# A change to a kernel

A Trainium2 kernel in Tile. Each change is traced through the code before it is run; then its result is given, and at the end why.

## The inputs

From the reference program:

~~~python
D_MODEL = 1024
BATCH = 1
SEQ = 2048
DEPTH = 2
HEAD_DIM = 64
N_HEADS = D_MODEL // HEAD_DIM
MEM_LEN = 256
MEM_HEADS = 4
SB_HEADS = (N_HEADS - MEM_HEADS) // 2
DIFF_HEADS = (N_HEADS - MEM_HEADS) // 2
DIFF_QK_DIM = HEAD_DIM // 2
DIFF_V_DIM = 2 * DIFF_QK_DIM
SWA_Q_HEADS = N_HEADS - MEM_HEADS
SWA_KV_HEADS = SWA_Q_HEADS // 4
SWA_GROUP = SWA_Q_HEADS // SWA_KV_HEADS
WINDOW = 128
BLOCK = 128
ROPE_THETA = 500000.0
ROPE_FRACTION = 4
MIX_WIDTH = N_HEADS * HEAD_DIM
DEEPNORM_ALPHA = (2 * DEPTH) ** 0.25
DEEPNORM_BETA = (8 * DEPTH) ** -0.25
LN_EPS = 1e-5
NEG_BIG = -1e30
N_EVEN = (DEPTH + 1) // 2
N_ODD = DEPTH // 2
EVEN_WIDTHS = (SB_HEADS * HEAD_DIM, SB_HEADS * HEAD_DIM, SB_HEADS * HEAD_DIM,
               DIFF_HEADS * 2 * DIFF_QK_DIM, DIFF_HEADS * 2 * DIFF_QK_DIM, DIFF_HEADS * DIFF_V_DIM,
               MEM_HEADS * HEAD_DIM, MIX_WIDTH)
EVEN_VALUE_SLOTS = (2, 5)
ODD_VALUE_SLOTS = (2,)
EVEN_IN = sum(EVEN_WIDTHS)
ODD_IN = sum(ODD_WIDTHS)
def setup_inputs(seed: int = 0) -> dict:
    key = jax.random.key(seed)
    ks = jax.random.split(key, 16)
    def nrm(k, shape, std):
        return std * jax.random.normal(k, shape, jnp.float32)
    fan = D_MODEL ** -0.5
    x = nrm(ks[0], (BATCH, SEQ, D_MODEL), 1.0)
    mem = nrm(ks[1], (BATCH, MEM_LEN, D_MODEL), 1.0)
    offsets = jax.random.randint(ks[2], (BATCH, 1), 0, 4096, dtype=jnp.int32)
    positions = offsets + jnp.arange(SEQ, dtype=jnp.int32)[None, :]
    memkv_scale = jnp.concatenate([jnp.ones((MEM_HEADS * HEAD_DIM,), jnp.float32),
                                   jnp.full((MEM_HEADS * HEAD_DIM,), DEEPNORM_BETA, jnp.float32)])
    out_std = MIX_WIDTH ** -0.5 * DEEPNORM_BETA
    return {
        'x': x,
        'mem': mem,
        'positions': positions,
        'w_in_even': nrm(ks[3], (N_EVEN, D_MODEL, EVEN_IN), fan) * _col_scale(EVEN_WIDTHS, EVEN_VALUE_SLOTS),
        'w_memkv_even': nrm(ks[4], (N_EVEN, D_MODEL, 2 * MEM_HEADS * HEAD_DIM), fan) * memkv_scale,
        'diff_lambda_even': nrm(ks[5], (N_EVEN, 4, DIFF_QK_DIM), 0.1),
        'diff_subln_even': 1.0 + nrm(ks[6], (N_EVEN, DIFF_V_DIM), 0.02),
        'w_out_even': nrm(ks[7], (N_EVEN, MIX_WIDTH, D_MODEL), out_std),
        'ln_g_even': 1.0 + nrm(ks[8], (N_EVEN, D_MODEL), 0.02),
        'ln_b_even': nrm(ks[9], (N_EVEN, D_MODEL), 0.02),
        'w_in_odd': nrm(ks[10], (N_ODD, D_MODEL, ODD_IN), fan) * _col_scale(ODD_WIDTHS, ODD_VALUE_SLOTS),
        'w_memkv_odd': nrm(ks[11], (N_ODD, D_MODEL, 2 * MEM_HEADS * HEAD_DIM), fan) * memkv_scale,
        'sinks_odd': nrm(ks[12], (N_ODD, SWA_Q_HEADS), 0.5),
        'w_out_odd': nrm(ks[13], (N_ODD, MIX_WIDTH, D_MODEL), out_std),
        'ln_g_odd': 1.0 + nrm(ks[14], (N_ODD, D_MODEL), 0.02),
        'ln_b_odd': nrm(ks[15], (N_ODD, D_MODEL), 0.02),
    }
def setup_inputs(seed=0):
    import zlib
    import numpy as np
    out = dict(_drawn_inputs(seed))
    spreads = {}
    factors = {'mem': 7.758,
     'w_memkv_even': 8.0,
     'diff_lambda_even': 8.0,
     'diff_subln_even': 8.0,
     'ln_g_even': 3.0,
     'ln_b_even': 2.848,
     'w_memkv_odd': 8.0,
     'sinks_odd': 64.0,
     'w_out_odd': 3.693,
     'ln_g_odd': 8.247,
     'ln_b_odd': 8.228}
    for name, (base, spread) in spreads.items():
        noise = np.random.default_rng([zlib.crc32(name.encode()), seed]).standard_normal(out[name].shape)
        drawn = base * np.exp(spread * noise) if base else spread * noise
        out[name] = jnp.asarray(drawn.astype(out[name].dtype))
    for name, factor in factors.items():
        out[name] = (out[name] * factor).astype(out[name].dtype)
    return out
~~~

## The kernel

This version passes the check below. Parts that the changes do not touch are left out, as marked.

~~~python
import math
from contextlib import ExitStack, contextmanager
import concourse.bass as bass
import concourse.tile as tile
from concourse import mybir
F32 = mybir.dt.float32
F32R = mybir.dt.float32r
BF16 = mybir.dt.bfloat16
I32 = mybir.dt.int32
AF = mybir.ActivationFunctionType
ALU = mybir.AluOpType
AX = mybir.AxisListType
S = 2048
D = 1024
P = 128
NB = S // P
TC = 512
NT = S // TC
NEG = -1e30
ALPHA = 4.0 ** 0.25
# ... lines 21 to 42 left out
class PinnedCore:
    def __init__(self, nc, tc, engines=("tensor", "vector", "scalar", "gpsimd")):
        for e in ("sync", "tensor", "vector", "scalar", "gpsimd"):
            setattr(self, e, Pinned(getattr(nc, e), tc) if e in engines else getattr(nc, e))
class Net:
    def __init__(self, ctx, tc, ins, out):
# ... lines 49 to 52 left out
        self.sb = ctx.enter_context(tc.tile_pool(name="sb", bufs=1))
        self.dr = ctx.enter_context(tc.tile_pool(name="dr", bufs=1, space=bass.MemoryType.DRAM))
        self.n = 0
        self.turns = {}
    def nm(self, base):
        self.n += 1
        return f"{base}_{self.n}"
    @contextmanager
    def phase(self, bufs, banks):
        old = getattr(self, "state", None)
        with ExitStack() as ctx:
# ... lines 64 to 71 stand in the diff
        width = {"big": 2048, "wo": 1024, "row": 2176, "ks": 2048, "ex": 2048,  "w": 1024, "rx": 1024, "gb": 1024, "kv": 2048, "cs": 1024, "vg": 1024}.get(tag, 512)
        n, pool = self.state[0][tag]
        return pool.tile([P, width] if shape is None else shape, dt, tag=tag, bufs=n, name=self.nm(tag))
    def psum(self, tag, shape=None):
        n, pool = self.state[1][tag]
        return pool.tile([P, 512] if shape is None else shape, F32, tag=tag, bufs=n, name=self.nm("ps" + tag))
    def tiny(self, w=8, dt=F32, tag="tiny", bufs=12):
        return self.sb.tile([P, w], dt, tag=tag, bufs=bufs, name=self.nm(tag))
    def dma(self, out, in_):
        out, in_ = (x.bitcast(F32) if x.dtype == F32R else x for x in (out, in_))
        self.nc.sync.dma_start(out, in_)
    def turn(self, key, pattern):
        k = self.turns.get(key, 0)
        self.turns[key] = k + 1
        return pattern[k % len(pattern)]
    def evac(self, out, in_, pattern="AV"):
        if self.turn(pattern, pattern) == "A":
            self.nc.scalar.copy(out, in_)
        else:
            self.nc.vector.tensor_copy(out, in_)
    def consts(self):
        nc, sb = self.nc, self.sb
        self.ident = sb.tile([P, P], F32, name="ident")
        self.dma(self.ident, self.i["consts"][0])
        self.identb = sb.tile([P, P], BF16, name="identb")
        nc.vector.tensor_copy(self.identb, self.ident)
        self.m_strict = sb.tile([P, P], BF16, name="m_strict")
        self.m_band = sb.tile([P, 2 * P], BF16, name="m_band")
        for k, dst in ((1, self.m_strict), (2, self.m_band[:, :P]), (3, self.m_band[:, P:])):
            t = self.t("c2")
# ... lines 102 to 111 left out
        nc.vector.tensor_copy(self.fold, self.ident[:, :64])
        nc.vector.tensor_add(self.fold, self.fold, self.ident[:, 64:])
        self.mhalf = sb.tile([P, 8], F32, name="mhalf")
        nc.vector.memset(self.mhalf, -0.5)
        dl = self.t("c2")
        self.dma(dl[:, :128], self.i["dl"].partition_broadcast(P))
        pr = self.t("c2")[:, :64]
# ... lines 119 to 122 left out
        ex = self.tiny(2)
        nc.scalar.activation(ex, sm, AF.Exp)
        self.nlam = sb.tile([P, 1], F32, name="nlam")
        nc.vector.tensor_sub(self.nlam, ex[:, 1:2], ex[:, 0:1])
# ... lines 127 to 132 left out
        self.sink = sb.tile([P, 12], F32, name="sink")
        self.dma(self.sink, self.i["sinks"].partition_broadcast(P))
    def rope_tables(self, k, sink):
        nc = self.nc
        for t in range(NT):
            posi = self.t("c2", I32)
# ... lines 139 to 151 left out
    def wtile(self, src):
        nc = self.nc
        raw = self.t("w")
        self.dma(raw, src)
        hi = self.t("w", F32R)
        lo = self.t("w", F32R)
# ... lines 158 to 160 left out
    def split(self, raw, tag):
        nc = self.nc
        hi, lo = self.t(tag, F32R), self.t(tag, F32R)
        nc.scalar.copy(hi, raw)
        nc.vector.tensor_sub(lo, raw, hi.bitcast(F32))
        return hi, lo
    def load_x(self, then):
        nc = self.nc
        self.xs = []
        for t in range(NT):
            row = []
            for h in range(2):
                hi, lo = self.t("big", F32R), self.t("big", F32R)
                n = 1024 if t or h else 512
                for c in range(0, 2048, n):
                    raw = self.t("w")[:, :n]
# ... lines 177 to 183 left out
    def xpart(self, t, c, k, sl=slice(0, 512)):
# ... lines 185 to 187 left out
        ps = self.psum("mm")
# ... lines 189 to 194 left out
    def spill_parts(self, ps, dst, t, scale=None):
        nc = self.nc
        hi = self.t("c2", F32R)
        lo = self.t("c2", F32R)
# ... lines 199 to 206 left out
    def rope(self, ps, cs, sn, shuf, t):
        nc = self.nc
        sl = slice(t * TC, (t + 1) * TC)
# ... lines 210 to 217 left out
    def layer1_proj(self):
        nc, dr = self.nc, self.dr
        W = self.i["we"]
# ... lines 221 to 230 left out
        self.om = dr.tile([2, P, S], F32, name="om")
        self.v1 = dr.tile([NB, P, 768], F32, name="v1")
        self.silu = [dr.tile([P, S], F32, name=f"silu{f}") for f in range(6)]
        self.m1 = dr.tile([8, P, S], F32, name="m1")
        self.mq = dr.tile([2, NT, P, 2, TC], F32R, name="mq")
# ... lines 236 to 241 left out
        next(kvs)
        rows = [18, 19, 1, 4, 2, 5]
        for t in range(NT):
            for w, dst in zip(ws, (self.sbq[0], self.sbk[0])):
                self.spill_parts(self.proj_t(w, t), dst, t)
            if t == 2:
                nxt = self.wtile(W[rows[0]])
            if t == 3:
                next(kvs)
        for k, dst in enumerate((0, 1, self.sbq[1], self.sbk[1], self.sbq[2], self.sbk[2])):
            w = nxt
            for t in range(NT):
                ps = self.proj_t(w, t)
                if k < 2:
                    q = self.t("c2")
                    nc.scalar.mul(q, ps, 0.125)
                    for hh in range(2):
                        qs = self.t("c2", F32R)
                        self.qstack_head(qs, q, hh)
                        self.dma(self.mq[dst, t, :, hh], qs)
                    next(tables)
                else:
                    self.spill_parts(ps, dst, t)
                    next(side)
                if t == 1:
                    nxt = self.wtile(W[rows[k + 1]]) if k < 5 else self.vtile(0)
                if t == 2 and k > 1 or t % 2 and k < 2 and k + t < 4:
                    next(kvs)
            if k == 1:
                side = self.memory(*self.mkv)
                kvs = self.memkv(self.i["wmo"], mem, False)
                next(kvs)
# ... lines 274 to 276 left out
        for _ in side:
            pass
        self.nc = plain
        self.ropes = [[self.t("w") for _ in range(2)] for _ in range(2)]
# ... lines 281 to 284 left out
        for p in range(3):
            for base, dst in ((9, self.dfq), (12, self.dfk)):
                w = nxt
                for t in range(NT):
                    if t == 2:
                        nxt = self.wtile(W[12 + p if base == 9 else 10 + p]) if base == 9 or p < 2 else None
                    r = self.rope(self.proj_t(w, t), *self.ropes[t // 2], SHUF_D, t % 2)
                    hi = self.t("c2", F32R)
                    lo = self.t("c2", F32R)
                    nc.scalar.copy(hi, r)
# ... lines 295 to 302 stand in the diff
            def store(t, ab, ang):
                nc.scalar.activation(ang, ang, AF.Sin)
                nc.scalar.activation(ab, ab, AF.Sin, bias=self.halfpi, scale=-1.0)
                self.dma(dst[0, :, t * TC:(t + 1) * TC], ab)
                self.dma(dst[1, :, t * TC:(t + 1) * TC], ang)
            return store
        yield from self.rope_tables(0, sink(self.rope1))
        yield from self.rope_tables(1, sink(self.rope2))
    def vtile(self, g):
        wv = []
        for c in range(0, 8, 4):
            raw, hi, lo = self.t("w", F32, [P, 4, 256]), self.t("w", F32R, [P, 4, 256]), self.t("w", F32R, [P, 4, 256])
            self.dma(raw, self.i["wv"][g, :, c:c + 4, :])
            self.nc.scalar.copy(hi, raw)
            self.nc.gpsimd.tensor_sub(lo, raw, hi.bitcast(F32))
            wv.append((hi, lo))
        return wv
    def values(self, g, ws, side):
        nc = self.nc
        wv = ws[0]
        for b in range(NB):
            ps = self.psum("mm")
            k = 0
            for c in range(8):
                for x_, w_ in ((0, 0), (0, 1), (1, 0)):
                    lhs = self.xpart(b // 4, c, x_, slice((b % 4) * P, (b % 4 + 1) * P))
                    nc.tensor.matmul(ps[:, :256], lhs, wv[c // 4][w_][:, c % 4, :], start=(k == 0), stop=(k == 23))
                    k += 1
            v = self.t("c2")
            self.evac(v[:, :256], ps[:, :256])
            self.dma(self.v1[b, :, 256 * g:256 * g + 256], v[:, :256])
            if b % 3 == 2:
                next(side, None)
            if b == 8:
                ws[0] = self.vtile(g + 1) if g < 2 else self.wtile(self.i["we"][9])
    def dup_parts(self, hi, lo, src, hh):
        nc = self.nc
        me, ot = slice(64 * hh, 64 * hh + 64), slice(64 - 64 * hh, 128 - 64 * hh)
        nc.scalar.copy(hi[me], src[me])
        nc.vector.tensor_sub(lo[me], src[me], hi[me].bitcast(F32))
        nc.scalar.copy(hi[ot], hi[me].bitcast(F32))
        nc.vector.tensor_copy(lo[ot], lo[me].bitcast(F32))
    def load_mem(self):
        mem = [self.t("w", F32, [P, 4, 256]) for _ in range(2)]
# ... lines 347 to 349 left out
    def memkv(self, W, mem, keep):
# ... lines 351 to 353 left out
        def load(f):
            w = self.t("w", F32, [P, 8, P])
            self.dma(w, W[f].rearrange("p (c f) -> p c f", c=8))
            return w
        nxt = load(0)
        for f in range(4):
            yield
            w, nxt = nxt, load(f + 1) if f < 3 else None
            if f < 2:
                ps = self.psum("mm")
# ... lines 364 to 366 left out
                for hh in range(2):
                    h_ = m[:, hh] if keep else self.t("c2", F32R, [P, 2, 256])
# ... lines 369 to 382 left out
    def tblocks(self, blocks, pattern="AV"):
        ps = self.psum("tp")
# ... lines 385 to 390 left out
    def softmax_pair(self, z, e, n0, sink=False):
# ... lines 392 to 420 left out
    def load_qstack(self, src, t):
        qs = self.t("qs", F32R, [P, 2, 2, 512])
# ... lines 423 to 428 left out
    def stick_breaking(self):
        nc = self.nc
        for p in range(3):
            if p == 0:
                qs = self.load_qstack(self.sbq[p], NT - 1)
# ... lines 434 to 441 left out
            for t in range(NT - 1, -1, -1):
                if p or t < NT - 1:
                    qs = self.load_qstack(self.sbq[p], t)
                sl = self.load_silu(self.silu[p], t)
                pv = self.psum("pv")
                for qi in range(3, -1, -1):
# ... lines 448 to 453 left out
                    for c in range(qb // 4, -1, -1):
# ... lines 455 to 457 left out
                        for hh in range(2):
# ... lines 459 to 466 left out
                            nc.scalar.activation(w[:, :m], z[:, :m], AF.Sigmoid, scale=0.125)
                            nc.scalar.activation(z[:, :m], z[:, :m], AF.Sigmoid, scale=-0.125)
# ... lines 469 to 473 left out
                            eng = nc.gpsimd if self.turn("mul", "PPPPV") == "P" else nc.vector
                            eng.tensor_mul(w[:, :m], w[:, :m], prr[:, lo:hi])
                            ws.append(w)
                        wT = [self.tblocks([w[:, j * P:(j + 1) * P] for j in range(m // P)]) for w in ws]
                        for j in range(m // P):
                            blk = c * 4 + j
                            for hh in range(2):
                                nc.tensor.matmul(pv[64 * hh:64 * hh + 64, qcol], vp[:, blk, 64 * hh:64 * hh + 64],
                                                 wT[hh][:, j * P:(j + 1) * P],
                                                 start=(hi == n and j == 0), stop=(c == 0 and j == m // P - 1))
                mt = self.t("c2")
                nc.vector.tensor_mul(mt, pv, sl)
                self.dma(self.m1[p, :, t * TC:(t + 1) * TC], mt)
    def differential(self):
        nc = self.nc
        self.nc = PinnedCore(nc, self.tc)
# ... lines 490 to 492 left out
        exps, pend, tail = [], [], []
        for c in range(NT - 1, -1, -1):
            self.load_dk(0, c)
        for c in range(NT):
# ... lines 497 to 500 left out
        def mixed(a, b):
            order = sorted([((i + 0.5) / len(a), 0, i) for i in range(len(a))] + [((i + 0.5) / len(b), 1, i) for i in range(len(b))])
            return [(a, b)[k][i] for _, k, i in order]
        def take(steps, k):
            for f in steps[:k]:
                f()
            del steps[:k]
        self.load_dq(0, 0, 0)
        for s in range(-2, len(units) + 1):
            scores, new = self.diff_scores(units[s + 2], rows) if s + 2 < len(units) else ([[]] * 4, [])
            mix = self.diff_mix(units[s + 1], rows) if 0 <= s + 1 < len(units) else [[]] * 4
            turns = self.diff_values(units[s], rows, tail) if 0 <= s < len(units) else []
            rest = tail[:]
            tail.clear()
            for b in range(4):
# ... lines 516 to 524 left out
                del exps[:2]
                beats += HEAD if s < 0 else 1
                n = max(0, int(total * beats / (4 * (len(units) + 2 * HEAD) * FILL)) - total + len(fill))
                work = mixed(work, fill[:n])
                del fill[:n]
                steps = mixed(scores[b], mix[b])
                if len(scores[b]) == 5 and mix[b]:
                    steps = scores[b][:2] + mix[b][:1] + scores[b][2:3] + mix[b][1:2] + scores[b][3:4] + mix[b][2:] + scores[b][4:]
                for f in mixed(steps, work):
                    f()
# ... lines 535 to 543 stand in the diff
            self.dma(k_[32 * g:32 * g + 32], self.dfk[p][g // 2, :, c * 512:c * 512 + 512].rearrange("(h r) t -> r h t", h=4))
        self.dk[p, c] = k_
    def load_dv(self, p, c):
        v = self.t("vc", F32, [P, 4, P])
        self.dma(v, self.v1[4 * c:4 * c + 4, :, 384 + p * P:384 + (p + 1) * P].rearrange("b k f -> k b f"))
        self.dv[p, c] = v
    def load_dq(self, p, k, h):
        for w in range(2):
            qs = self.t("qs", F32R, [P, 4, 256])
            lo = (k if w else 3 - k) * TC + 256 * (h if w else 1 - h)
            for g in range(4):
                self.dma(qs[32 * g:32 * g + 32], self.dfq[p][g % 2, :, lo:lo + 256].rearrange("(h r) t -> r h t", h=4))
            self.dq[p, k, h, w] = qs
    def diff_parts(self, unit):
        p, k, j = unit
        hi = 4 * (3 - k) + 3 - j
        return ((hi, 3 - k, 3 - j, (hi + 1) * P, 0), (4 * k + j, k, j, (4 * k + j + 1) * P, (hi + 1) * P))
    def diff_scores(self, unit, rows):
        p, k, j = unit
        scale = 32 ** -0.5
        parts = self.diff_parts(unit)
        def begin():
            if j == 0:
                self.dsum[p, k] = self.tiny(16, tag="s0", bufs=2)
# ... lines 568 to 573 left out
        def chunk(hc, w, c):
# ... lines 575 to 577 left out
            if c == 0 and w == 0:
                if hc == 0:
                    begin()
                rows[unit][0].append((self.t("row"), self.tiny(8, tag="mn", bufs=8)))
# ... lines 582 to 592 left out
            nc.vector.tensor_scalar(e[:, col + lo:col + hi], z[:, :m], -scale, before, ALU.mult, ALU.min,
                                    accum_out=mn[:, c:c + 1])
            if w and c == 0:
                first, k_ = rows[unit][0][hc][1], (parts[0][3] + 511) // 512
                nc.vector.tensor_reduce(first[:, :1], first[:, :k_], AX.X, ALU.min)
# ... lines 598 to 600 left out
        def exps(hc, w):
# ... lines 602 to 606 left out
            self.nc.scalar.activation(e[:, col:col + n], e[:, col:col + n], AF.Exp, bias=mn[:, 4 * w + (w and n > 512):4 * w + (w and n > 512) + 1], scale=-1.0, accum_out=acc)
        order = [(w, c) for w in range(2) for c in range((parts[w][3] + 511) // 512)]
        return ([[lambda hc=hc, w=w, c=c: chunk(hc, w, c) for w, c in order] for hc in range(4)],
                [lambda hc=hc, w=w: exps(hc, w) for hc in range(4) for w in range(2)])
    def diff_mix(self, unit, rows):
# ... lines 612 to 622 left out
        def mix(hh):
# ... lines 624 to 627 left out
            sl = slice(n, 17 * P)
            self.nc.vector.scalar_tensor_tensor(x[:, sl], y[:, sl], cf[hh][:, 1:2], x[:, sl], ALU.mult, ALU.add)
# ... lines 630 to 632 left out
    def diff_values(self, unit, rows, tail):
        p, k, j = unit
        parts = self.diff_parts(unit)
        def turn(w, c, hh, wT):
            qb, t, qi, n, col = parts[w]
            if j == 0 and c == 0 and hh == 0:
                self.dsl[p, t] = self.load_silu(self.silu[3 + p], t)
            lo, hi = col + c * 512, col + min(n, c * 512 + 512)
            wT.append(self.tblocks([rows[unit][0][2 * hh][0][:, b:b + P] for b in range(lo, hi, P)], EVAC_C))
        def product(w, c, half, wT):
            qb, t, qi, n, col = parts[w]
            nch = (n + 511) // 512
            if j == 0 and c == 0 and half == 0:
                self.dpv[p, t] = self.psum("pv")
            pv = self.dpv[p, t]
            for i in range(2 * half, min(2 * half + 2, qb + 1 - 4 * c)):
                for hh in range(2):
                    self.nc.tensor.matmul(pv[64 * hh:64 * hh + 64, qi * P:(qi + 1) * P], self.dv[p, c][:, i, 64 * hh:64 * hh + 64],
                                          wT[hh][:, i * P:(i + 1) * P], start=(c == 0 and i == 0), stop=(4 * c + i == qb))
            if j == 3 and c == nch - 1 and half:
                self.diff_norm(p, t, self.dsum[p, k][:, 8 * w:8 * w + 8], pv, tail)
# ... lines 654 to 657 left out
        for w in (1, 0):
            for c in range((parts[w][3] + 511) // 512):
                wT = []
                out.append(([lambda w=w, c=c, hh=hh, wT=wT: turn(w, c, hh, wT) for hh in range(2)],
                            [lambda w=w, c=c, half=half, wT=wT: product(w, c, half, wT) for half in range(2)]))
        return out
    def diff_norm(self, p, t, s0, pv, tail):
        uT = self.t("c2")
        self.nc.scalar.copy(uT, pv)
        x = {}
        def turn():
# ... lines 669 to 675 stand in the diff
            x["sq"] = self.t("c2")
            self.nc.scalar.activation(x["sq"], x["u"], AF.Square)
        def sums():
            v, t0 = self.tiny(8), self.tiny(8)
            self.nc.vector.reduce_sum(v, x["sq"].rearrange("p (h d) -> p h d", d=64), axis=AX.X)
            self.nc.vector.scalar_tensor_tensor(t0, s0, EPS, s0, ALU.mult, ALU.mult)
            self.nc.vector.scalar_tensor_tensor(v, v, 1.0 / 64, t0, ALU.mult, ALU.add)
            x["v"] = v
        def power():
            self.nc.gpsimd.tensor_tensor(x["v"], x["v"], self.mhalf, ALU.pow)
            u = x["u"].rearrange("p (h d) -> p h d", d=64)
            self.nc.gpsimd.tensor_mul(u, u, x["v"].unsqueeze(2).to_broadcast([P, 8, 64]))
        def back():
# ... lines 689 to 701 stand in the diff
        wo, raws, parts, res = {}, {}, {}, {}
        blocks = [(h, tb) for h in range(2) for tb in range(NB - 1, -1, -1)]
        def wload(h, k):
            raws[k] = self.t("rx", F32, [P, 512])
            self.dma(raws[k], i["woute"][tiles[k], :, 512 * h:512 * h + 512])
        def wsplit(k):
            w = self.t("wo", F32R, [P, 2, 512])
            self.nc.scalar.copy(w[:, 0, :], raws[k])
            self.nc.gpsimd.tensor_sub(w[:, 1, :], raws[k], w[:, 0, :].bitcast(F32))
            wo[k] = w
        def load(f):
            if f < len(blocks):
                h, tb = blocks[f]
                m = self.t("mp", F32, [P, 5, P])
                for k, (a, b) in ((0, (0, 3)), (3, (6, 8))):
                    self.dma(m[:, k:k + b - a], self.m1[a:b, :, tb * P:(tb + 1) * P].rearrange("f p t -> p f t"))
                parts[f] = m
        def resid(f):
            h, tb = blocks[f]
            res[f] = self.t("rx", F32, [P, 512])
            self.dma(res[f], i["x"][tb, :, 512 * h:512 * h + 512])
        def split(f):
            if f < len(blocks):
                m = parts[f]
                mh, ml = self.t("mp", F32R, [P, 5, P]), self.t("mp", F32R, [P, 5, P])
                self.nc.scalar.copy(mh, m)
                self.nc.gpsimd.tensor_sub(ml, m, mh.bitcast(F32))
                parts[f] = mh, ml
        def products(f, c):
            if c == 0:
                res["ps"] = self.psum("mm")
            for k, (a, b) in enumerate(((0, 0), (0, 1), (1, 0))):
                self.nc.tensor.matmul(res["ps"], parts[f][a][:, c, :], wo[c][:, b, :], start=(c == 0 and k == 0), stop=(c == 4 and k == 2))
        def finish(f):
            h, tb = blocks[f]
            self.nc.vector.scalar_tensor_tensor(res[f], res[f], ALPHA, res["ps"], ALU.mult, ALU.add)
            self.dma(self.rp[tb, :, 512 * h:512 * h + 512], res[f])
        for f in range(len(blocks)):
            h, tb = blocks[f]
            if tb == NB - 1:
                steps = [lambda h=h: wload(h, 0), lambda h=h: wload(h, 1)]
                for k in range(5):
                    steps.append(lambda k=k: wsplit(k))
                    if k < 3:
                        steps.append(lambda h=h, k=k: wload(h, k + 2))
                if f == 0:
                    steps = [lambda: load(0)] + steps + [lambda: split(0), lambda: load(1)]
                yield steps
            yield ([lambda f=f: resid(f), lambda f=f: split(f + 1)] + [lambda f=f, c=c: products(f, c) for c in range(5)]
                   + [lambda f=f: load(f + 2), lambda f=f: finish(f)])
    def memory(self, mk, mv):
        chunks = [(f, t) for f in range(2) for t in range(NT)]
# ... lines 754 to 758 left out
        e, wT, pv = {}, {}, {}
        cols = [slice(qi * P, (qi + 1) * P) for qi in range(4)]
        for u in range(34):
            if u > 1:
                k, qi = (u - 2) // 4, (u - 2) % 4
                f, t = chunks[k]
                if qi == 0:
                    pv[k] = self.psum("pv")
                self.mem_values(wT[u - 2], cols[qi], mv[:, :, f * P:(f + 1) * P], pv[k])
                if qi == 3:
                    o = self.t("c2")
                    self.evac(o, pv[k])
                    self.dma(self.om[f, :, t * TC:(t + 1) * TC], o)
            if 0 < u < 33:
                wT[u - 1] = self.mem_turn(e[u - 1])
# ... lines 774 to 778 left out
            yield
    def load_wo(self, wsrc, tiles, tag, cols=slice(0, 1024)):
        w = []
        n = cols.stop - cols.start
        for c in tiles:
            raw = self.t("rx", F32, [P, n])
            self.dma(raw, wsrc[c, :, cols])
            wt = self.t(tag, F32R, [P, 2, n])
            self.nc.scalar.copy(wt[:, 0, :], raw)
            self.nc.gpsimd.tensor_sub(wt[:, 1, :], raw, wt[:, 0, :].bitcast(F32))
            w.append(wt)
        return w
    def m_block(self, msrc, spans, tb):
        n = sum(b - a for a, b in spans)
        m, mh, ml = self.t("mp", F32, [P, n, P]), self.t("mp", F32R, [P, n, P]), self.t("mp", F32R, [P, n, P])
        k = 0
        for a, b in spans:
            self.dma(m[:, k:k + b - a], msrc[a:b, :, tb * P:(tb + 1) * P].rearrange("f p t -> p f t"))
            k += b - a
        self.nc.scalar.copy(mh, m)
        self.nc.gpsimd.tensor_sub(ml, m, mh.bitcast(F32))
        return mh, ml
    def out_mm(self, mp, w, hs):
        ps = self.psum("mm")
        n = len(w)
        k = 0
        for c in range(n):
            for a, b in ((0, 0), (0, 1), (1, 0)):
                self.nc.tensor.matmul(ps, mp[a][:, c, :], w[c][:, b, hs], start=(k == 0), stop=(k == 3 * n - 1))
                k += 1
        return ps
    def out_part(self, w, msrc, spans, xres, dst, tb, cols):
        nc = self.nc
        mp = self.m_block(msrc, spans, tb)
        n = cols.stop - cols.start
        r = self.t("rx", F32, [P, n])
# ... lines 815 to 826 stand in the diff
            st = self.tiny(12, tag="st", bufs=2)
            for h in range(2):
                hs = slice(h * 512, h * 512 + 512)
                ps = self.out_mm(mp, w, hs)
                if alpha is None:
                    nc.vector.tensor_add(r[:, hs], r[:, hs], ps)
                else:
                    nc.vector.scalar_tensor_tensor(r[:, hs], r[:, hs], alpha, ps, ALU.mult, ALU.add)
                nc.vector.bn_stats(st[:, 6 * h:6 * h + 6], r[:, hs])
            mvr = self.tiny(2)
            nc.vector.bn_aggr(mvr, st.rearrange("p (a s) -> p a s", a=2))
            rs = self.tiny(1)
            nc.gpsimd.tensor_scalar_add(rs, mvr[:, 1:2], EPS)
            nc.gpsimd.tensor_tensor(rs, rs, self.mhalf[:, :1], ALU.pow)
            nb = self.tiny(1)
            nc.vector.scalar_tensor_tensor(nb, mvr[:, 0:1], -1.0, rs, ALU.mult, ALU.mult)
# ... lines 843 to 865 stand in the diff
        self.nc.gpsimd.tensor_sub(qs[ot], src[me], qs[me].bitcast(F32))
    def qstack_from(self, src):
        qs = self.t("qs", F32R, [P, 2, 512])
        for hh in range(2):
            self.qstack_head(qs[:, hh, :], src, hh)
        return qs
    def rope2_chunk(self, ps, t, scale, n=P):
        nc = self.nc
        sl = slice(t * TC, (t + 1) * TC)
        cs = self.t("cs", F32, [P, 2, 512])
        self.dma(cs[:n], self.rope2[:, :n, sl].rearrange("k p t -> p k t"))
        q = self.t("c2")
        nc.scalar.mul(q[:n], ps[:n], scale)
        sw = self.t("c2")
        nc.vector.stream_shuffle(sw[:n], q[:n], SHUF_S)
        nc.gpsimd.tensor_mul(q[:n], q[:n], cs[:n, 0, :])
        nc.gpsimd.tensor_mul(sw[:n], sw[:n], cs[:n, 1, :])
        nc.gpsimd.tensor_add(q[:n], q[:n], sw[:n])
        return q
    def load_silu(self, src, t):
        sl = self.t("sl")
        self.dma(sl, src[:, t * TC:(t + 1) * TC])
        return sl
    def swa_scores(self, qb, head, qs, qcol, ks):
# ... lines 890 to 893 left out
        lo = n0 + qb % 4 * P
        for hh in range(2):
            nc.tensor.matmul(z[:, hh, n0:], self.identb, self.m_band[:, n0:], start=True, stop=False)
            for k in range(2):
                nc.tensor.matmul(z[:, hh, n0:], qs[:, hh, qcol], ks[:, k, lo:lo + 256 - n0], start=False, stop=(k == 1))
        nc.vector.tensor_copy(z[:, :, ns], self.sink[:, head:head + 2])
# ... lines 900 to 904 left out
    def swa_values(self, qb, wT, qcol, vg, pv):
        nb = 2 - (qb == 0)
        for i in range(nb):
            blk = qb - nb + 1 + i
            for hh in range(2):
                j = hh * nb + i
                self.nc.tensor.matmul(pv[64 * hh:64 * hh + 64, qcol], vg[blk // 4][:, blk % 4, :], wT[:, j * P:(j + 1) * P],
                                      start=(i == 0), stop=(i == nb - 1))
    def gates(self, W, dst, om=None, m1=None, order=None):
        nc = self.nc
        ws = {}
        for f, t in order or [(f, t) for f in range(8) for t in range(NT)]:
            if f not in ws:
                ws[f] = self.wtile(W[f])
            sl = slice(t * TC, (t + 1) * TC)
            ps = self.proj_t(ws[f], t)
            sg = self.t("c2")
            nc.scalar.activation(sg, ps, AF.Sigmoid)
            nc.vector.tensor_mul(sg, ps, sg)
            if om is not None and f >= 6:
                o = self.t("c2")
                self.dma(o, om[f - 6, :, sl])
                nc.vector.tensor_mul(sg, sg, o)
# ... lines 928 to 933 stand in the diff
        self.v2 = [dr.tile([NT, P, 256], F32, name=f"v2_{g}") for g in range(3)]
        for g in range(3):
            w = self.wtile(self.i["wo"][g])
            for t in t_order:
                sl = slice(t * TC, (t + 1) * TC)
                ps = self.proj_t(w, t)
                vt = self.t("c2")
                nc.vector.tensor_copy(vt[:64], ps[64:])
                r = self.rope2_chunk(ps, t, 1.0, 64)
                hi, lo = self.t("c2", F32R), self.t("c2", F32R)
                nc.scalar.copy(hi[:64], r[:64])
                nc.vector.tensor_sub(lo[:64], r[:64], hi[:64].bitcast(F32))
                self.dma(self.k2[g][:, 0, sl], hi[:64])
                self.dma(self.k2[g][:, 1, sl], lo[:64])
                tp = self.psum("tp")
                for j in range(4):
                    nc.tensor.transpose(tp[:, j * 64:(j + 1) * 64], vt[:64, j * P:(j + 1) * P], self.ident[:64, :64])
                v = self.t("c2")
                nc.vector.tensor_copy(v[:, :256], tp[:, :256])
                self.dma(self.v2[g][t], v[:, :256])
    def layer2(self):
        nc = self.nc
# ... lines 956 to 962 stand in the diff
            return wts[f]
        def queries(i):
            f, t = order[i]
            got = {}
            def part(n):
                if n == 0:
                    got["ps"] = self.psum("mm")
# ... lines 970 to 972 left out
                        self.nc.tensor.matmul(got["ps"], w[a][:, c, :], self.xpart(t, c, b), start=(c == 0 and k == 0),
                                              stop=(c == 7 and k == 2))
                if n == 3:
                    if f < 6:
                        q = self.rope2_chunk(got["ps"], t, 0.125)
                    else:
                        q = self.t("c2")
# ... lines 980 to 984 left out
        def load_k(i):
            f, t = order[i]
            if f < 6:
                ks[f, t] = self.t("kc", F32R, [P, 2, 640])
# ... lines 989 to 991 left out
            elif i % 4 == 0:
                ks[f] = self.t("kc", F32R, [P, 2, 2, 256])
                self.dma(ks[f], self.mk2[f - 6])
        def load_v(i):
            f, t = order[i]
            if f < 6:
                vs[f, t] = self.t("vg", F32, [P, 4, 64])
                self.dma(vs[f, t], self.v2[f // 2][t].rearrange("p (j d) -> p j d", j=4))
            elif i % 4 == 0:
                vs[f] = self.t("vg", F32, [P, 2, P])
                self.dma(vs[f], self.mv2[:, :, (f - 6) * P:(f - 5) * P])
            sls[i] = self.load_silu(self.silu2[f], t)
        cols = [slice(qi * P, (qi + 1) * P) for qi in range(4)]
# ... lines 1005 to 1009 left out
        for u in range(128 + 4):
            while fill and fill[0][0] <= u:
                fill.pop(0)[1]()
            if u % 4 == 0 and u < 124:
                load_k(u // 4 + 1)
            if u > 3:
                i, qi = (u - 4) // 4, (u - 4) % 4
                f, t = order[i]
                if qi == 0:
                    pvs[i] = self.psum("pv")
                if f < 6:
                    v = {t_: vs.get((f, t_)) for t_ in (t - 1, t)}
                    self.swa_values(4 * t + qi, wTs.pop(u - 4), cols[qi], v, pvs[i])
# ... lines 1023 to 1029 stand in the diff
                f, t = order[(u - 3) // 4]
                wTs[u - 3] = self.swa_turn(4 * t + (u - 3) % 4, es.pop(u - 3)) if f < 6 else self.mem_turn(es.pop(u - 3))
            if u < 128:
                i, qi = u // 4, u % 4
                f, t = order[i]
                if f < 6:
                    es[u] = self.swa_scores(4 * t + qi, 2 * f, qss[i], cols[qi], ks[f, t])
                else:
                    es[u] = self.mem_scores(qss[i], cols[qi], ks[f])
            if u % 4 == 3 and u < 124:
                load_v(u // 4 + 1)
        self.nc = nc
    def run(self):
        nc, dr, i = self.nc, self.dr, self.i
        with self.phase({"big": 16, "w": 13, "c2": 9, "mv": 2}, {"mm": 3, "z": 2, "tp": 2, "pv": 1}):
            self.layer1_proj()
# ... lines 1046 to 1075 stand in the diff
        net.run()
    return net
def layout(inputs):
    import numpy as np
    a = {k: np.asarray(v) for k, v in inputs.items()}
    def tiles(w):
# ... lines 1082 to 1084 left out
    we, wo = a["w_in_even"][0], a["w_in_odd"][0]
    cq, ck, cv, cm, cg = (wo[:, s:e] for s, e in ((0, 768), (768, 960), (960, 1152), (1152, 1408), (1408, 2432)))
# ... lines 1087 to 1090 left out
    for col, per, half in ((0, 32, 4), (1, 64, 8)):
# ... lines 1092 to 1095 left out
    return {
        "x": np.ascontiguousarray(x.reshape(NB, P, D)),
        "xT": np.ascontiguousarray(x.reshape(NT, TC, 2, 4, P).transpose(0, 2, 4, 3, 1).reshape(NT, 2, P, 2048)),
# ... lines 1099 to 1104 left out
        "wo": tiles(np.concatenate([kv, cq, cm, cg], 1)),
# ... lines 1106 to 1110 left out
        "woute": np.ascontiguousarray(a["w_out_even"][0].reshape(8, P, D)),
        "wouto": np.ascontiguousarray(a["w_out_odd"][0].reshape(8, P, D)),
        "ln_ge": np.ascontiguousarray(a["ln_g_even"][0]),
        "ln_be": np.ascontiguousarray(a["ln_b_even"][0]),
        "ln_go": np.ascontiguousarray(a["ln_g_odd"][0]),
        "ln_bo": np.ascontiguousarray(a["ln_b_odd"][0]),
    }
def kernel(**inputs):
# ... lines 1119 to 1122 left out
    for name, arr in layout(inputs).items():
        arrays[f"in_{name}_dram"] = arr
        args[name] = nc.dram_tensor(f"in_{name}_dram", arr.shape, mybir.dt.from_np(arr.dtype), kind="ExternalInput").ap()
    out = nc.dram_tensor("out_0_dram", (NB, P, D), F32, kind="ExternalOutput").ap()
# ... lines 1127 to 1130 left out
~~~

## The check

Each version is built for the chip and then run in the instruction-level simulator with its race detector on. The run must end, and the outputs must be finite and agree with the reference within bounds. A version can fail by a data race, a semaphore race, a deadlock, NaN or inf, wrong values, a read of memory that it has not written, or a refusal by the build. The simulator fills memory that was never written with NaN and refuses most reads of bytes that still belong to an earlier tile. Tile gives a tile its slot at its first write; tiles of one tag take their slots in the order in which the code first writes them, while other ready work may be reordered; a deadlock over slots is found when the kernel is built.

## Change 1, to the kernel above

~~~diff
--- before.py
+++ after.py
@@ -64,8 +64,11 @@
             pools = {}
             for k, n in bufs.items():
                 pools[k] = n, ctx.enter_context(self.tc.tile_pool(name=self.nm("p" + k), bufs=1, reuse_waits="tile"))
-            ps = ctx.enter_context(self.tc.tile_pool(name=self.nm("pp"), bufs=1, space=bass.MemoryType.PSUM, reuse_waits="tile"))
-            self.state = ({**(old[0] if old else {}), **pools}, {k: (n, ps) for k, n in banks.items()})
+            if banks:
+                ps = ctx.enter_context(self.tc.tile_pool(name=self.nm("pp"), bufs=1, space=bass.MemoryType.PSUM, reuse_waits="tile"))
+                banks = {k: (n, ps) for k, n in banks.items()}
+            old = old or ({}, {})
+            self.state = ({**old[0], **pools}, {**old[1], **banks})
             yield
         self.state = old
     def t(self, tag, dt=F32, shape=None):
@@ -295,8 +298,9 @@
                     nc.gpsimd.tensor_sub(lo, r, hi.bitcast(F32))
                     self.dma(dst[p][0, :, t * TC:(t + 1) * TC], hi)
                     self.dma(dst[p][1, :, t * TC:(t + 1) * TC], lo)
-        self.gates(W[20:28], self.silu, self.om, self.m1,
-                   [(f, t) for f in range(6) for t in range(NT)] + [(f, t) for t in range(NT) for f in (6, 7)])
+        for _ in self.gates(W[20:28], self.silu, self.om, self.m1,
+                            [(f, t) for f in range(6) for t in range(NT)] + [(f, t) for t in range(NT) for f in (6, 7)]):
+            pass
     def rope_all(self):
         nc = self.nc
         def sink(dst):
@@ -535,9 +539,9 @@
                 exps += new[2 * b:2 * b + 2]
                 take(rest, -(-len(rest) // (4 - b)))
         take(pend, 9)
-        take(tail, 99)
         take(fill, len(fill))
         self.nc = nc
+        return tail
     def load_dk(self, p, c):
         k_ = self.t("kc", F32R, [P, 4, 512])
         for g in range(4):
@@ -669,7 +673,6 @@
             x["tp"] = self.psum("tp")
             for j in range(4):
                 self.nc.tensor.transpose(x["tp"][:, j * P:(j + 1) * P], uT[:, j * P:(j + 1) * P], self.ident)
-        def copy():
             x["u"] = self.t("c2")
             self.nc.scalar.copy(x["u"], x["tp"])
         def square():
@@ -689,13 +692,12 @@
             x["tb"] = self.psum("tp")
             for j in range(4):
                 self.nc.tensor.transpose(x["tb"][:, j * P:(j + 1) * P], x["u"][:, j * P:(j + 1) * P], self.ident)
-        def scale():
             mt = self.t("c2")
             self.nc.vector.scalar_tensor_tensor(mt, x["tb"], self.subg, self.dsl[p, t], ALU.mult, ALU.mult)
             self.dma(self.m1[3 + p, :, t * TC:(t + 1) * TC], mt)
         def nothing():
             pass
-        tail.extend([turn, copy, square, sums, power, nothing, nothing, back, scale])
+        tail.extend([turn, nothing, square, sums, power, nothing, nothing, back])
     def filler(self):
         i = self.i
         tiles = (0, 1, 2, 6, 7)
@@ -815,12 +817,12 @@
         self.dma(r, xres[tb, :, cols])
         nc.vector.scalar_tensor_tensor(r, r, ALPHA, self.out_mm(mp, w, slice(0, n)), ALU.mult, ALU.add)
         self.dma(dst[tb, :, cols], r)
-    def out_proj(self, w, msrc, spans, res, alpha, lng, lnb, sink):
+    def out_proj(self, w, msrc, spans, res, alpha, lng, lnb, tbs):
         nc = self.nc
         g, b = self.t("gb"), self.t("gb")
         self.dma(g, lng.partition_broadcast(P))
         self.dma(b, lnb.partition_broadcast(P))
-        for tb in range(NB - 1, -1, -1):
+        for tb in tbs:
             mp = self.m_block(msrc, spans, tb)
             r = self.t("rx")
             self.dma(r, res[tb])
@@ -843,23 +845,56 @@
             nc.scalar.activation(r, r, AF.Identity, bias=nb, scale=rs)
             nc.gpsimd.tensor_mul(r, r, g)
             nc.vector.tensor_add(r, r, b)
-            sink(tb, r)
-    def x2_sink(self):
-        nc = self.nc
+            yield tb, r
+    def join(self, tail):
+        nc, i = self.nc, self.i
+        self.nc = PinnedCore(nc, self.tc, ("tensor",))
         self.x2 = self.dr.tile([NB, P, D], F32, name="x2")
-        self.xraw = {}
-        def sink(tb, r):
+        order = (3, 0, 2, 1)
+        last = order[-1]
+        tbs = [4 * t + q for t in order for q in range(3, -1, -1)]
+        xs, raws = {}, {}
+        w = self.load_wo(i["woute"], (3, 4, 5), "big")
+        raws[0] = self.t("big")
+        blocks = self.out_proj(w, self.m1, ((3, 6),), self.rp, None, i["ln_ge"], i["ln_be"], tbs)
+        def turn(tb, r):
             self.dma(self.x2[tb], r)
             t, q = tb // 4, tb % 4
+            sl = slice(q * P, (q + 1) * P)
             for h in range(2):
-                if (t, h) not in self.xraw:
-                    self.xraw[t, h] = self.t("ex" if (t, h) == (0, 1) else "big")
-                raw = self.xraw[t, h].rearrange("p (c t) -> p c t", c=4)
                 ps = self.psum("tp")
                 for j in range(4):
-                    nc.tensor.transpose(ps[:, j * P:(j + 1) * P], r[:, (4 * h + j) * P:(4 * h + j + 1) * P], self.ident)
-                nc.scalar.copy(raw[:, :, q * P:(q + 1) * P], ps.rearrange("p (c t) -> p c t", c=4))
-        return sink
+                    self.nc.tensor.transpose(ps[:, j * P:(j + 1) * P], r[:, (4 * h + j) * P:(4 * h + j + 1) * P], self.ident)
+                view = [ps.rearrange("p (c t) -> p c t", c=4)]
+                if t == last:
+                    if h not in raws:
+                        raws[h] = self.t("ex")
+                    nc.scalar.copy(raws[h].rearrange("p (c t) -> p c t", c=4)[:, :, sl], view[0])
+                else:
+                    if (t, h) not in xs:
+                        xs[t, h] = self.t("big", F32R), self.t("big", F32R)
+                    hi, lo = (x.rearrange("p (c t) -> p c t", c=4)[:, :, sl] for x in xs[t, h])
+                    nc.scalar.copy(hi, view[0])
+                    nc.vector.tensor_sub(lo, view[0], hi.bitcast(F32))
+        ready = []
+        for k in range(NB):
+            ready.append(next(blocks))
+            for f in tail[:3]:
+                f()
+            del tail[:3]
+            if len(ready) > 2:
+                turn(*ready.pop(0))
+        self.xs = [[xs.get((t, h)) for h in range(2)] for t in range(NT)]
+        gates = self.gates(i["wo"][11:19], self.silu2, order=[(f, t) for t in order for f in range(2)])
+        for k in range(6):
+            next(gates)
+            if ready:
+                turn(*ready.pop(0))
+                if not ready:
+                    self.xs[last] = [self.split(raws[h], "big") for h in range(2)]
+        for _ in gates:
+            pass
+        self.nc = nc
     def qstack_head(self, qs, src, hh):
         me, ot = slice(64 * hh, 64 * hh + 64), slice(64 - 64 * hh, 128 - 64 * hh)
         self.nc.scalar.copy(qs[me], src[me])
@@ -928,6 +963,7 @@
                 self.dma(m1[f, :, sl], sg)
             else:
                 self.dma(dst[f][:, sl], sg)
+            yield
     def layer2_kv(self, t_order):
         nc, dr = self.nc, self.dr
         self.k2 = [dr.tile([64, 2, S], F32R, name=f"k2_{g}") for g in range(3)]
@@ -956,7 +992,7 @@
         self.nc = PinnedCore(nc, self.tc, ("tensor",))
         W = self.i["wo"]
         wts, qss, sls, es, wTs, pvs, ks, vs = {}, {}, {}, {}, {}, {}, {}, {}
-        order = [(f, t) for f in range(7) for t in range(NT)] + [(7, t) for t in range(NT - 1, -1, -1)]
+        order = [(f, t) for f in range(7) for t in range(NT)] + [(7, t) for t in (3, 0, 2, 1)]
         def weights(f):
             if f not in wts:
                 wts[f] = self.wtile(W[3 + f])
@@ -1023,7 +1059,7 @@
                 else:
                     self.mem_values(wTs.pop(u - 4), cols[qi], vs[f], pvs[i])
                 if qi == 3:
-                    mt = self.t("c2")
+                    mt = self.t("mt")
                     nc.vector.tensor_mul(mt, pvs.pop(i), sls.pop(i))
                     self.dma(self.m2[f, :, t * TC:(t + 1) * TC], mt)
             if 2 < u < 131:
@@ -1046,30 +1082,28 @@
         with self.phase({"kv": 6, "qs": 2, "row": 5, "wb": 6, "wT": 6, "sl": 2, "c2": 2}, {"z": 4, "tp": 3, "pv": 1}):
             self.stick_breaking()
         self.rp = dr.tile([NB, P, D], F32, name="rp")
-        with self.phase({"wo": 5, "mp": 5, "rx": 2, "row": 9, "c2": 3, "sl": 2, "wT": 4, "vc": 4, "qs": 4, "kc": 6},
-                        {"mm": 1, "z": 3, "tp": 2, "pv": 2}):
-            self.differential()
         self.silu2 = [dr.tile([P, S], F32, name=f"silu2_{f}") for f in range(8)]
         self.m2 = dr.tile([8, P, S], F32, name="m2")
-        with self.phase({"big": 16}, {}):
-            with self.phase({"ex": 1}, {}):
-                with self.phase({"mp": 6, "rx": 6, "gb": 2}, {"mm": 4, "tp": 4}):
-                    w = self.load_wo(i["woute"], (3, 4, 5), "big")
-                    self.out_proj(w, self.m1, ((3, 6),), self.rp, None, i["ln_ge"], i["ln_be"], self.x2_sink())
-                with self.phase({"w": 6, "c2": 8, "cs": 2}, {"mm": 6, "tp": 2}):
-                    xs = {t: [self.split(self.xraw[t, h], "big") for h in range(2)] for t in range(NT - 1, -1, -1)}
-                    self.xs = [xs[t] for t in range(NT)]
-                    first = [(f, t) for t in range(NT - 1, -1, -1) for f in range(2)]
-                    self.gates(i["wo"][11:19], self.silu2, order=first)
-                    self.layer2_kv(range(NT))
-                    self.gates(i["wo"][11:19], self.silu2, order=[(f, t) for f in range(2, 8) for t in range(NT)])
-            with self.phase({"sl": 2, "vg": 4, "wT": 3, "e": 4, "kc": 2, "c2": 4, "qs": 2, "cs": 2, "w": 5},
-                            {"mm": 2, "z": 2, "tp": 2, "pv": 2}):
-                self.layer2()
-        with self.phase({"rx": 6, "mp": 8, "big": 8, "gb": 2}, {"mm": 8}):
-            w = self.load_wo(i["wouto"], range(8), "big")
-            self.out_proj(w, self.m2, ((0, 8),), self.x2, ALPHA, i["ln_go"], i["ln_bo"],
-                          lambda tb, r: self.dma(self.out[tb], r))
+        with self.phase({"c2": 3, "sl": 2}, {}):
+            with self.phase({"wo": 5, "mp": 5, "rx": 2, "row": 9, "wT": 4, "vc": 4, "qs": 4, "kc": 6},
+                            {"mm": 1, "z": 3, "tp": 2, "pv": 2}):
+                tail = self.differential()
+            with self.phase({"big": 16}, {}):
+                with self.phase({"w": 4, "c2": 2}, {"mm": 5, "tp": 3}):
+                    with self.phase({"ex": 1, "mp": 6, "rx": 5, "gb": 2}, {}):
+                        self.join(tail)
+                    with self.phase({"w": 6, "c2": 8, "cs": 2}, {}):
+                        self.layer2_kv(range(NT))
+                        for _ in self.gates(i["wo"][11:19], self.silu2, order=[(f, t) for f in range(2, 8) for t in range(NT)]):
+                            pass
+                with self.phase({"vg": 4, "wT": 3, "e": 4, "kc": 2, "mt": 1, "qs": 2, "cs": 2, "w": 5},
+                                {"mm": 2, "z": 2, "tp": 2, "pv": 2}):
+                    self.layer2()
+            with self.phase({"mp": 8, "rx": 6, "big": 8, "gb": 2}, {"mm": 8}):
+                w = self.load_wo(i["wouto"], range(8), "big")
+                tbs = [4 * t + q for t in (3, 0, 2, 1) for q in range(3, -1, -1)]
+                for tb, r in self.out_proj(w, self.m2, ((0, 8),), self.x2, ALPHA, i["ln_go"], i["ln_bo"], tbs):
+                    self.dma(self.out[tb], r)
 def build(tc, ins, out):
     with ExitStack() as ctx:
         net = Net(ctx, tc, ins, out)
~~~

### Trace

1. The hunks in order.
 - `phase`: a PSUM pool opens only if `banks` is given, and inner tags override inherited ones.
 - Layer 1: loops over the now generator `gates`.
 - `differential`: returns `tail` instead of draining it.
 - `diff_norm`: 9 steps become 8; `copy` joins `turn` and `scale` joins `back`.
 - `out_proj`: becomes a generator over `tbs`.
 - `x2_sink`: becomes `join`, with tags `big`, `ex`, `rx`, `mp`, `gb`, `w`, `c2` and banks `mm`, `tp`.
 - `gates`: yields.
 - `layer2`: the last order is (3,0,2,1), and `mt` takes its own tag.
 - `run`: phases are nested with new counts.

2. `phase`. With `banks` empty, `{**old[1], **banks}` keeps the enclosing PSUM pool. `old = old or ({}, {})` handles the first phase, but `self.state = old` then restores a pair of empty dicts, which the next phase accepts. For join, `{"mm": 5, "tp": 3}` is 8 banks, and the differential phase's 1+3+2+2 = 8 have closed. PSUM fits.

3. Does the late tail read closed memory? `uT` is a `c2` tile of the outer `{"c2": 3, "sl": 2}` phase, and `dsl` is an `sl` tile of it; both stay open. `pv` was copied by `self.nc.scalar.copy(uT, pv)` at once, before that PSUM pool closed. `s0` and `v` live in `self.sb`. `x["u"]` gets whatever `c2` the state holds when `turn` runs. If that was inside differential, the outer pool is still open. Nothing dangles.

4. Does join read `m1[3:6]` before the tail writes it? A unit has parts t = 3-k and t = k, so k=1 ends with t = 1 and 2; `units` itself is left out. Join starts with t = 3, 0 (blocks k = 0..7). With at most two norms pending the tail has at most 16 steps, three per block, done by k = 5 at the latest. The first t = 2 block is k = 8, later in code order, so its read follows the write.

5. `big` in join: 3 weights, 4 tiles each for t = 3, 0, 2 (12), and `raws[0]`, makes 16. The splits of t=1 need 4 more. The three weights free after the last `out_mm`, and `raws[0]` frees after its own split, before lo of h=1. Would rotation give the 20th tile the slot of a live `xs`? Slots come from a free pool. The passing code shows it too: `ropes` holds 4 of 13 `w` slots while 5 `wtile` calls take 15 tiles. The count is exact and closes.

6. `rx` in join: the pop at `len(ready) > 2` leaves 3 live tiles at most, plus the next block's, within 5. `mp` holds 3 per block, within 6. Tail `c2`: `u` and `sq`, then `mt` after `sums` frees `sq`; 2 suffice.

7. `w` in join: 4 slots. `order=[(f, t) for t in order for f in range(2)]` gives (0,3),(1,3),(0,0),(1,0),... The first `wtile` takes raw0, hi0, lo0 and raw0 frees. The second takes raw1, hi1, lo1 while hi0 and lo0 are still needed through (0,1). That is hi0, lo0, raw1, hi1, lo1 = 5 live against 4. The split lines 158-160 are left out, but `raw`, `hi`, `lo` are three tiles of one tag, and lo must come from raw. Tensor work is pinned to code order, so (0,0) comes after (1,3), which needs lo1. The printed tags point to a slot cycle here. `layer2` uses `"w": 5` for just such an overlap.

8. Space in join, KiB per partition: outer c2 6, sl 4, big 16×8 = 128, w 16, c2 4, ex 8, mp 6×1.5 = 9, rx 20, gb 8. The sum is 203. The old differential phase is 20+12.5+4+76.5+6+4+8+8+16+48 = 203 as well, so this fits as that did.

9. Space in the `layer2_kv` phase. The outer `w` and `c2` stay open while inner ones are added. Outer c2 3×2048 = 6144, sl 2×2048 = 4096, big 16×8192 = 131072, outer w 4×4096 = 16384, outer c2 2×2048 = 4096, inner w 6×4096 = 24576, inner c2 8×2048 = 16384, cs 2×4096 = 8192. The sum is 210944 bytes = 206 KiB. The Trainium skill's SBUF page gives 224 KiB less 16 KiB of descriptor scratch, about 208 KiB (about 212,800 bytes), leaving about 1,900.

10. The `sb` pool lives through the kernel, before padding: ident 512, identb 256, m_strict 256, m_band 512, tiny 12×32 = 384, s0 2×64 = 128, mn 8×32 = 256, st 2×48 = 96, mhalf 32, sink 48, nlam 4. That is 2484 bytes without `fold`, `subg` or `halfpi`. 210944 + 2484 = 213428, which is about 600 bytes over about 212,800. Are all tags of the phase really used? `wtile`, `c2` and `cs` in `rope2_chunk` are used in `layer2_kv`, and the outer `w` and `c2` were used by join's gates. The excess stands. The old phase had 128+8+24+16+8 = 184 there.

11. Layer2 phase: `mt` 1 replaces `c2` 4, with outer c2 3 and sl 2 inherited. The total is unchanged (8 KiB of c2 before, 6+2 now), and PSUM is 8 banks. The query `c2` pair, q and sw, fits 3. The final phase is far smaller, about 138 KiB. `m2` and `x2` are fully written before they are read, with t = 1 last in both orders.

12. Ranking. Two faults stand, both met while building: the kv phase exceeds SBUF by a few hundred bytes at least, and join's `w` tag is one slot short. Pool sizes are fixed by the traced tags, so a refusal for space is expected ahead of the slot cycle, which needs scheduling. The printed lines do not settle that order, so deadlock is the close second. The forecast is a refusal by the build for lack of space.

Verdict before the run: the build refuses it (chance of passing: 6 in 100).

### Result

The version was refused by the build.

~~~text
ValueError: Not enough space for pool "pcs_3790" with 8 kb per partition, max_allocated=0 in MemoryType.SB. There was 6.96875 kb per partition left
  Pool allocated at kernel.py:66
  line 1162, in kernel: build(tc, args, out)
  line 1108, in build: with ExitStack() as ctx:
~~~

## Trying a fix

Steps 9 and 10 found this: `cs` needs 8 KiB, 6.96875 remain. Pools may take 204.97 KiB; the phase takes 206. Step 7's slot cycle also stands, so join's `w` becomes 5. Four slots serve the kv phase's sequential weights, and `rx` 4 pays for join's fifth.

~~~diff
--- before.py
+++ after.py
@@ -1090,8 +1090,8 @@
                 tail = self.differential()
             with self.phase({"big": 16}, {}):
-                with self.phase({"w": 4, "c2": 2}, {"mm": 5, "tp": 3}):
-                    with self.phase({"ex": 1, "mp": 6, "rx": 5, "gb": 2}, {}):
+                with self.phase({"w": 5, "c2": 2}, {"mm": 5, "tp": 3}):
+                    with self.phase({"ex": 1, "mp": 6, "rx": 4, "gb": 2}, {}):
                         self.join(tail)
-                    with self.phase({"w": 6, "c2": 8, "cs": 2}, {}):
+                    with self.phase({"w": 4, "c2": 8, "cs": 2}, {}):
                         self.layer2_kv(range(NT))
                         for _ in self.gates(i["wo"][11:19], self.silu2, order=[(f, t) for f in range(2, 8) for t in range(NT)]):
~~~

The kv phase falls to 202 KiB and join stays at 203, both under 204.97. Five `w` slots hold two split weights while the second raw tile is read. Four `rx` slots cover three live rows, since `turn` pops at three. The kv phase finishes each weight before the next, so four slots suffice. The remaining risk is a slot cycle or a read order in left-out lines, such as how the last norms reach `tail`. Chance of passing: 77 in 100.

The patched version passed the check.

The run confirms that the version builds and passes, though not on a chip. The patch cures the space fault. It gives up one `rx` slot of lookahead in join and two inner `w` slots. Dropping the inner `w`, so that the outer five serve, was another place. "Step 7's slot cycle also stands" guesses at left-out lines 158-160: no run showed it, and neither join's `w` nor its `rx` was tested alone.

## Why change 1 failed

Every pool open at one time takes its own bytes from the SBUF left on each partition, which is the rule behind the message. The Trainium skill's SBUF page gives about 208 KiB usable. An inner tag hides the outer one by name only: the outer pool keeps its bytes. Before change 1 the same work ran in a phase of 184 KiB, with no outer `w`, `c2` or `sl`.

On a chip. The build refuses this version, so no program exists and nothing reaches a chip.

The trace in hindsight. The forecast was right. Steps 9 and 10 decided it: 210944 + 2484 = 213428 bytes, about 600 over about 212,800, a lower bound, since `fold`, `subg` and `halfpi`, among others, were not counted; the message implies 1056 bytes over.

The result settles step 12's doubt about which fault the build reports first: space. Step 7's slot shortage in join was not run with the space fault gone, and it rests on the left-out body of `wtile`. The patched version has `"w": 5`, exactly the five counted, so it does not have that shortage. Step 4 rested on the left-out `units`; the patched version keeps the order it relied on and passes.

To carry over. When phases are nested so that an inner phase redeclares a tag that the outer one holds, add both pools in bytes, along with every inherited pool and the kernel-long `sb` pool, against the usable SBUF per partition.
